# A change to a kernel

A Trainium2 kernel in raw Bass. Each change is traced through the code before it is run; then its result is given, and at the end why.

## The inputs

From the reference program:

~~~python
D_MODEL = 2048
BATCH = 1
SEQ = 512
DEPTH = 1
GRID_W = 64
CTX_LEN = 256
MLA_HEADS = 6
MLA_NOPE = 128
MLA_ROPE = 64
MLA_V = 128
MLA_Q_LORA = 512
MLA_KV_LORA = 256
ML_HEADS = 4
ML_DH = 192
ML_CHUNK = 64
ML_CONV = 3
NA_HEADS = 4
NA_DH = 128
NA_KR = 8
NA_KC = 16
D_FF = 256 * ((8 * D_MODEL // 3 + 255) // 256)
FFN_CONV = 3
ROPE_BASE = 10000.0
EPS = 1e-6
Q_BLOCK = 128
N_MOD = 6
MLA_W = MLA_HEADS * MLA_V
ML_W = ML_HEADS * ML_DH
NA_W = NA_HEADS * NA_DH
D_MIX = MLA_W + ML_W + NA_W
IN_SIZES = (MLA_Q_LORA, MLA_KV_LORA, MLA_ROPE, ML_W, ML_W, ML_W, ML_W, 2 * ML_HEADS, 2 * ML_HEADS, NA_W, NA_W, NA_W)
D_IN = sum(IN_SIZES)
IN_OFFSETS = tuple(sum(IN_SIZES[:i + 1]) for i in range(len(IN_SIZES) - 1))
kernel_name = 'hybrid_mla_mlstm_natten_convffn_dit'
_drawn_inputs = setup_inputs
def setup_inputs(seed: int = 0) -> dict:
    key = jax.random.key(seed)
    ks = jax.random.split(key, 25)
    f32 = jnp.float32
    L = DEPTH
    def nrm(i, shape, scale):
        return jax.random.normal(ks[i], shape, f32) * scale
    return {
        'x': nrm(0, (BATCH, SEQ, D_MODEL), 1.0),
        'c': nrm(1, (BATCH, D_MODEL), 1.0),
        'ctx': nrm(2, (BATCH, CTX_LEN, D_MODEL), 1.0),
        'c_ctx': nrm(3, (D_MODEL,), 1.0),
        'ada_w': nrm(4, (L, D_MODEL, N_MOD * D_MODEL), 0.5 * D_MODEL ** -0.5),
        'ada_b': nrm(5, (L, N_MOD * D_MODEL), 0.02),
        'norm1_g': 1.0 + nrm(6, (L, D_MODEL), 0.02),
        'norm2_g': 1.0 + nrm(7, (L, D_MODEL), 0.02),
        'w_in': nrm(8, (L, D_MODEL, D_IN), D_MODEL ** -0.5),
        'mla_q_norm': 1.0 + nrm(9, (L, MLA_Q_LORA), 0.02),
        'mla_kv_norm': 1.0 + nrm(10, (L, MLA_KV_LORA), 0.02),
        'mla_w_uq': nrm(11, (L, MLA_Q_LORA, MLA_HEADS * (MLA_NOPE + MLA_ROPE)), MLA_Q_LORA ** -0.5),
        'mla_w_uk': nrm(12, (L, MLA_KV_LORA, MLA_HEADS * MLA_NOPE), MLA_KV_LORA ** -0.5),
        'mla_w_uv': nrm(13, (L, MLA_KV_LORA, MLA_HEADS * MLA_V), MLA_KV_LORA ** -0.5),
        'ml_conv_w': nrm(14, (L, ML_CONV, 2 * ML_W), ML_CONV ** -0.5),
        'ml_conv_b': nrm(15, (L, 2 * ML_W), 0.02),
        'ml_i_bias': nrm(16, (L, 2, ML_HEADS), 0.1),
        'ml_f_bias': jnp.linspace(3.0, 6.0, ML_HEADS, dtype=f32) + nrm(17, (L, 2, ML_HEADS), 0.1),
        'na_rpb': nrm(18, (L, NA_HEADS, 2 * NA_KR - 1, 2 * NA_KC - 1), 0.1),
        'w_out': nrm(19, (L, D_MIX, D_MODEL), D_MIX ** -0.5),
        'ffn_w_up': nrm(20, (L, D_MODEL, 2 * D_FF), D_MODEL ** -0.5),
        'ffn_conv_w': nrm(21, (L, FFN_CONV, 2 * D_FF), FFN_CONV ** -0.5),
        'ffn_conv_b': nrm(22, (L, 2 * D_FF), 0.02),
        'ffn_w_down': nrm(23, (L, D_FF, D_MODEL), D_FF ** -0.5),
        'final_norm_g': 1.0 + nrm(24, (D_MODEL,), 0.02),
    }
def setup_inputs(seed=0):
    import zlib
    import numpy as np
    out = dict(_drawn_inputs(seed))
    spreads = {}
    factors = {'ctx': 3.367,
     'ada_b': 2.983,
     'norm1_g': 8.0,
     'norm2_g': 8.0,
     'mla_q_norm': 8.0,
     'mla_kv_norm': 8.0,
     'mla_w_uq': 3.843,
     'mla_w_uk': 4.146,
     'ml_conv_w': 2.955,
     'ml_conv_b': 64.0,
     'ml_i_bias': 28.896,
     'na_rpb': 8.0,
     'ffn_conv_b': 8.0,
     'final_norm_g': 8.212}
    for name, (base, spread) in spreads.items():
        noise = np.random.default_rng([zlib.crc32(name.encode()), seed]).standard_normal(out[name].shape)
        drawn = base * np.exp(spread * noise) if base else spread * noise
        out[name] = __import__('jax').numpy.asarray(drawn.astype(out[name].dtype))
    for name, factor in factors.items():
        out[name] = (out[name] * factor).astype(out[name].dtype)
    return out
~~~

## The kernel

This version passes the check below. Parts that the changes do not touch are left out, as marked.

~~~python
from contextlib import ExitStack
import concourse.bass as bass
from concourse import mybir
F32 = mybir.dt.float32
F32R = mybir.dt.float32r
ACT = mybir.ActivationFunctionType
ALU = mybir.AluOpType
AX_X = mybir.AxisListType.X
P = 128
DM, SEQ, CTX = 2048, 512, 256
TOK = SEQ + CTX
KT = DM // P
GRID_W = 64
ROWS = SEQ // GRID_W
MLA_H, NOPE, ROPE, MLA_V, Q_LORA, KV_LORA = 6, 128, 64, 128, 512, 256
ML_H, ML_D = 4, 192
ML_W = ML_H * ML_D
HALF = ML_D // 2
NA_H, NA_D, NA_KR, NA_KC = 4, 128, 8, 16
NA_W = NA_H * NA_D
# ... lines 21 to 25 left out
NA_SCALE = float(NA_D) ** -0.5
ML_SCALE = float(ML_D) ** -0.5
EPS = 1e-6
NEG = -1e30
QT = SEQ // P
# ... lines 31 to 37 stand in the diff
O_QL, O_KV, O_KR, O_MQ, O_MK, O_MV, O_MO, O_I, O_F, O_NQ, O_NK, O_NV = OFF[:-1]
def _tiles(at, width):
    return [at + P * n for n in range(width // P)]
BOTH = _tiles(O_KV, KV_LORA) + [None] + _tiles(O_NK, NA_W) + _tiles(O_MK, ML_W) + _tiles(O_MV, ML_W) + _tiles(O_NV, NA_W)
LAT = _tiles(O_QL, Q_LORA) + _tiles(O_MQ, ML_W) + _tiles(O_MO, ML_W) + _tiles(O_NQ, NA_W)
# ... lines 43 to 46 left out
LATER = BOTH[NFB:] + LAT[1:]
CONV = _tiles(O_MQ, ML_W) + _tiles(O_MK, ML_W)
VALS = _tiles(O_MV, ML_W) + _tiles(O_NV, NA_W)
V_COLS = P * len(VALS)
def kind_of(col):
    if col in CONV:
# ... lines 53 to 58 stand in the diff
VU = [u for u, kind in enumerate(KINDS) if kind == "value"]
def row_of(col):
    return P * IN_TILES.index(col)
R_KR = P * IN_TILES.index(None)
R_GATE = R_KR + ROPE
# ... lines 64 to 68 left out
    def at(self, name, shape, offset, dt=F32):
        per = 4
        for n in shape[1:]:
            per *= n
        assert offset + per <= self.size, (name, offset, per)
        return self.nc.alloc_sbuf_tensor_at(name, shape, dt, offset=self.base + offset)
# ... lines 75 to 77 left out
T_X = 142976
QG_AT = 139264
SUMS_AT = 137216
def build_program(nc, A, out):
    outer = ExitStack()
    with outer:
        def sb(name, shape, dt=F32, ctx=outer):
            return ctx.enter_context(nc.sbuf_tensor(name, shape, dt))
        def ps(name, shape, ctx):
            return ctx.enter_context(nc.psum_tensor(name, shape, F32))
        def sem(name):
            return outer.enter_context(nc.semaphore(name))
        proj = nc.dram_tensor("proj", [NI * P, TOK], F32, kind="Internal").ap()
        mix = nc.dram_tensor("mix", [DM, SEQ], F32, kind="Internal").ap()
        vtok = nc.dram_tensor("vtok", [TOK, V_COLS], F32, kind="Internal").ap()
# ... lines 93 to 103 left out
        lat = dict(wq=ground.at("a_w_uq", [P, Q_LORA // P, MLA_H * (NOPE + ROPE)], RING_F),
# ... lines 105 to 107 left out
                   w_ld=sem("a_weights_loaded"), q_ld=sem("a_q_loaded"), k_ld=sem("a_kv_loaded"), qg_ok=sem("a_q_g_done"),
                   sq_ok=sem("a_square_done"), qs_ok=sem("a_q_square_summed"))
        early = dict(x_hi=ground.at("x_hi", [P, KT, SEQ], T_X, F32R), x_lo=ground.at("x_lo", [P, KT, SEQ], T_X + 32768, F32R),
# ... lines 111 to 117 left out
        def front_sem(name):
            spent.append(front.enter_context(nc.semaphore(name)))
# ... lines 120 to 123 left out
def stage_front(nc, A, sb, ps, sem, pool_sem, proj, vtok, ones, eps, mod, bias_ada, g1col, g2col, gfcol, sc_ffn, lat):
    HB = KT // 2
    RING = 6
    NF = NFB + 1
    ORDER = (0, 2, 1, 3, 4)
    ends = []
    with ExitStack() as ctx:
# ... lines 131 to 139 left out
        st = [sb(f"i_stage{s}", [P, TOK], F32, ctx) for s in range(2)]
# ... lines 141 to 148 left out
        pt = [ps(f"i_ps{s}", [P, 1024], ctx) for s in range(2)]
# ... lines 150 to 185 left out
        w_ld = [sem(f"i_w_loaded{s}") for s in range(2)]
# ... lines 187 to 190 left out
        ps_ok = [sem(f"i_psum_read{s}") for s in range(2)]
# ... lines 192 to 194 left out
        tv_ok = sem("i_vals_turned")
# ... lines 196 to 198 left out
        stored = [sem(f"i_stored{s}") for s in range(2)]
# ... lines 200 to 203 left out
        turn = sem("i_ada_turned")
        mod_ok = sem("i_mod_done")
        REST = NI - NF
        PAIRS = REST // 2
        MID = (NB - NFB) // 2
        slot_free, done, last = [], [0, 0], [None, None]
# ... lines 210 to 217 left out
        with nc.Block() as block:
# ... lines 219 to 295 left out
            def take(act, u):
                s, slot, w = u % 2, (u + NF) % 2, width_of(u)
                act.wait_ge(mm_ok, u + 1)
                act.wait_ge(*slot_free[u + NF])
                if KINDS[u] == "conv":
                    c = CONV.index(LATER[u])
                    if u == CONVS[0]:
# ... lines 303 to 308 stand in the diff
            def give(act, u):
                s, slot, w = u % 2, (u + NF) % 2, width_of(u)
                if u - 1 in VU:
                    n = VU.index(u - 1)
                    act.wait_ge(tv_ok, n + 1)
                    if n >= 1:
                        act.wait_ge(v_st, 16 * n)
                    nc.scalar.activation(vs[:, :, :].rearrange("p k c -> p (k c)"),
                                         px[:, 2 * (n % 2):2 * (n % 2) + 2, :].rearrange("p a c -> p (a c)")[:, 0:TOK],
                                         ACT.Copy).then_inc(vt_ok, 1)
# ... lines 319 to 346 left out
            def _(act):
# ... lines 348 to 358 left out
                nc.scalar.activation(rstd[:, 0:SEQ], px[:, 0, :], ACT.Sqrt, bias=eps[:, 0:1],
                                     scale=1.0 / DM).then_inc(rt, 1)
                nc.scalar.activation(rstd[:, SEQ:TOK], px[:, 1, 0:CTX], ACT.Sqrt, bias=eps[:, 0:1],
                                     scale=1.0 / DM).then_inc(rt, 1)
# ... lines 363 to 644 left out
SM_AT = 58368
# ... lines 646 to 649 left out
NSM_AT = 80128
LOADED = (MLA_H * MLA_V + ML_W) // P
# ... lines 652 to 654 left out
def stage_mix(nc, A, sb, ps, sem, proj, vtok, mix, ones, eps, front, spent, ends, lat, early):
    rrow = nc.dram_tensor("rrow", [2 * ML_H, KEYT, SEQ], F32, kind="Internal").ap()
    em = nc.dram_tensor("em", [2 * ML_H, SEQ], F32, kind="Internal").ap()
    with ExitStack() as ctx:
        ident = sb("m_ident", [P, P], F32, ctx)
        ccol = sb("l_ccol", [P, KEYT, 36], F32, ctx)
        rqs = sb("a_q_scale", [P, QT], F32, ctx)
        whole = sb("m_arena", [P, ARENA // 4], F32, ctx)
        arena = Arena(nc, nc.sbuf_base - ARENA, ARENA)
        ml = dict(q=arena.at("l_q", [HALF, 2 * ML_H, SEQ], ML_AT),
                  k=arena.at("l_k", [HALF, 2 * ML_H, TOK], ML_AT + 16384),
                  og=arena.at("l_o", [HALF, 2 * ML_H, SEQ], ML_AT + 40960),
                  v=arena.at("l_v", [P, KEYT, 2 * ML_H, P], ML_AT + 57344),
                  causal=arena.at("l_causal", [P, 2, P], RING_AT + 4096 * SLOTS_R),
                  pick=arena.at("l_pick", [P, P], RING_AT + 4096 * SLOTS_R + 1024),
# ... lines 670 to 677 stand in the diff
def stage_mla(nc, A, arena, ps, sem, proj, ones, eps, ident, rqs, rows_st, front, spent, ends, ml, lat):
    ccol, rrow, em = ml["ccol"], ml["rrow"], ml["em"]
    wq, ql, kl, gq, gk = (lat[n] for n in ("wq", "ql", "kl", "gq", "gk"))
    w_ld, q_ld, k_ld = (lat[n] for n in ("w_ld", "q_ld", "k_ld"))
    QK, KK = Q_LORA // P, KV_LORA // P
    HD = NOPE + ROPE
# ... lines 684 to 694 left out
    rope = arena.at("a_rope", [P, 2, TOK], 88064)
# ... lines 696 to 728 left out
    r_ok = sem("l_r_rows_ready")
    ct = sem("l_c_turned")
    ce = sem("l_c_read")
    JOBS = [("qn", h) for h in range(MLA_H)] + [("qr", i) for i in range(PAIR)] + \
# ... lines 733 to 955 left out
def stage_heads(nc, A, arena, ps, sem, proj, vtok, mix, ident, ones, rqs, rows_st, mla, ml, na, early):
    with ExitStack() as ctx:
        banks = ps("m_banks", [P, 8, SEQ], ctx)
        def bank(a, n=1):
            return banks[:, a:a + n, :].rearrange("p a t -> p (a t)")
        q_n, q_r, k_n, k_r, v = mla
        def mla_score(mm, s, h, t):
            half = slice(ROPE * (h % 2), ROPE * (h % 2) + ROPE)
            for a, b in ((0, SEQ), (SEQ, TOK)):
# ... lines 965 to 988 stand in the diff
                sp.wait_ge(rows_st, 64)
                for dst, at, w in ((ml["q"], O_MQ, SEQ), (ml["k"], O_MK, TOK), (ml["og"], O_MO, SEQ)):
                    r = row_of(at)
                    sp.dma_start(dst[:, :, :], proj[r:r + ML_W, 0:w].rearrange("(a p) t -> p a t", p=HALF)).then_inc(ml_ld, 16)
                for kt in range(KEYT):
                    sp.dma_start(ml["v"][:, kt, :, 0:HALF], vtok[kt * P:(kt + 1) * P, 0:ML_W].rearrange("p (a c) -> p a c", c=HALF)
                                 ).then_inc(ml_ld, 16)
                sp.dma_start(ml["causal"][:, :, :], A["causal"]).then_inc(two.c_ld, 16)
                sp.dma_start(ml["pick"][:, :], A["pick"]).then_inc(two.c_ld, 16)
                for n in range(SLOTS_R):
                    two.load_rows(sp, n)
                sp.wait_ge(one.o_ok, MLA_H)
                sp.wait_ge(one.oe_ok, MLA_H)
                two.load_floors(sp)
# ... lines 1003 to 1016 stand in the diff
                        two.put(sp, n // KEYT - 2, mix)
# ... lines 1018 to 1031 stand in the diff
            def _(pe):
                def to_mlstm(u):
                    if u == 0:
                        pe.wait_ge(ml_ld, 16 * (3 + KEYT))
                        pe.wait_ge(one.e_ok, one.UNITS)
                    two.score(pe, u)
                one.tensor(pe, to_mlstm)
                pe.wait_ge(one.oe_ok, MLA_H)
                two.tensor(pe)
                def after(u):
                    if u == 1:
                        two.turn_floors(pe)
                    if u in (2, 3):
# ... lines 1045 to 1059 stand in the diff
                        dve.wait_ge(early["hi_ok"], 1)
                        nc.vector.tensor_tensor(w_lo[:, :, :], w_raw[:, :, :], w_hi[:, :, :].bitcast(F32),
                                                ALU.subtract).then_inc(early["lo_ok"], 1)
                    if u >= 12:
                        for k in range(2 * (u - 12), min(2 * (u - 12) + 2, LOW_EARLY)):
                            dve.wait_ge(early["mh_ok"], k + 1)
# ... lines 1066 to 1073 stand in the diff
                one.gpsimd(pool)
# ... lines 1075 to 1085 stand in the diff
                        two.added(pool, ML_H - 1)
                        two.gated(pool, ML_H - 1)
                three.gpsimd(pool, after)
            @block.scalar
            def _(act):
                def head_out(h):
                    if h >= 2:
                        act.wait_ge(one.stored[h % 2], 16 * (h // 2))
                    nc.scalar.activation(one.o[h % 2][:, :], bank(6), ACT.Copy).then_inc(one.oe_ok, 1)
                    act.wait_ge(one.oe_ok, h + 1)
                    act.dma_start(mix[h * P:(h + 1) * P, :], one.o[h % 2][:, :]).then_inc(one.stored[h % 2], 16)
                def drain(u):
                    two.weights(act, u)
                one.scalar(act, head_out, drain)
                two.scalar(act)
                for n in range(2):
                    act.wait_ge(one.stored[n], 16 * (MLA_H // 2))
# ... lines 1103 to 1109 stand in the diff
                        nc.scalar.activation(w_hi[:, :, :], w_raw[:, :, :], ACT.Copy).then_inc(early["hi_ok"], 1)
                    if u >= 11:
                        for k in range(3 * (u - 11), min(3 * (u - 11) + 3, LOADED)):
                            if k == 0:
                                act.wait_ge(mix_ld[0], 16)
# ... lines 1115 to 1124 stand in the diff
    at += 3072 * lag
    pn = [arena.at(f"{tag}_normed{n}", [P, TOK], at + 3072 * n) for n in range(lag)]
    at += 3072 * lag
    pT = [arena.at(f"{tag}_probT{n}", [P, KEYT, SEQ], at + 12288 * n) for n in range(2)]
# ... lines 1129 to 1140 stand in the diff
    r_ok = sem(f"{tag}_inv_done")
    n_ok = sem(f"{tag}_normed")
    t_ok = sem(f"{tag}_turned")
    ta_ok = sem(f"{tag}_turned_read_act")
# ... lines 1145 to 1158 stand in the diff
            mm.then_inc(o_ok, 1)
# ... lines 1160 to 1172 stand in the diff
                pe.wait_ge(n_ok, w + 1)
                if w >= 1:
                    pe.wait_ge(ta_ok, w)
                    pe.wait_ge(tv_ok, w)
                for k in range(KEYT):
                    mm = nc.tensor.transpose(t_ps[:, k * P:(k + 1) * P], pn[w % lag][:, k * P:(k + 1) * P], ident[:, :])
                mm.then_inc(t_ok, 1)
# ... lines 1180 to 1186 stand in the diff
            if h >= 2:
                dve.wait_ge(o_ok, h - 1)
            nc.vector.tensor_copy(pT[h % 2][:, 4:KEYT, t * P:(t + 1) * P],
                                  t_ps[:, 4 * P:KEYT * P].rearrange("p (k q) -> p k q", q=P)).then_inc(tv_ok, 1)
# ... lines 1191 to 1240 stand in the diff
            if h >= 2:
                act.wait_ge(o_ok, h - 1)
            nc.scalar.activation(pT[h % 2][:, 0:4, t * P:(t + 1) * P],
                                 t_ps[:, 0:4 * P].rearrange("p (k q) -> p k q", q=P), ACT.Copy).then_inc(ta_ok, 1)
        def out(h):
            act.wait_ge(o_ok, h + 1)
            head_out(h)
        def turn_and_out(u):
            turned(u - lag)
# ... lines 1250 to 1271 stand in the diff
    ORDER = ORDER_R
    UNITS = ML_H * KEYT
    SLOTS = SLOTS_R
    AHEAD = 3
    q, k, og, v = ml["q"], ml["k"], ml["og"], ml["v"]
# ... lines 1277 to 1281 left out
    DEN = slice(HALF, P)
    s_ps = [bank(n) for n in range(3)]
    o_ps = [[bank(3 + 2 * d + n) for n in range(2)] for d in range(2)]
    b_ps = bank(7)
    def lat_widths(st):
# ... lines 1287 to 1301 stand in the diff
    bc_ok = sem("g_inv_spread")
    cd_ok = sem("g_den_columns")
    ci_ok = sem("g_column_inv")
    rcol = arena.at("g_column_inv_at", [P, 2 * QT], WORK_AT + 12288)
    h_ok = sem("g_scaled")
    ha_ok = sem("g_head_added")
    hg_ok = f.hg_ok = sem("g_head_gated")
    stored = f.stored = sem("g_stored")
    def load_rows(sp, n):
        h, st, s = n // KEYT, ORDER[n % KEYT], n % SLOTS
        if n >= SLOTS:
            sp.wait_ge(v_ok, n - SLOTS + 1)
        at = 0
        for d in (1, 0):
            w = SEQ if st >= QT else lat_widths(st)[1 - d]
            t0 = st * P if st < QT and d == 0 else 0
            src = bass.AP(rrow.tensor, ((ML_H * d + h) * KEYT + st) * SEQ + t0, [[0, P], [1, w]])
# ... lines 1319 to 1322 left out
    def put(sp, h, mix):
        sp.wait_ge(hg_ok, 2 * (h + 1))
        r = MLA_H * MLA_V + h * ML_D
        sp.dma_start(mix[r:r + ML_D, :].rearrange("(a p) t -> p a t", p=HALF), ho[:, :, :]).then_inc(stored, 16)
# ... lines 1327 to 1360 left out
        h, st, s = n // KEYT, ORDER[n % KEYT], n % SLOTS
# ... lines 1362 to 1366 left out
        at = 0
# ... lines 1368 to 1372 left out
    def scalar(act):
        def read_sums(h):
            act.wait_ge(v_ok, KEYT * (h + 1))
            if h >= 1:
                act.wait_ge(ha_ok, 2 * h)
            for d in range(2):
                for n in range(2):
                    nc.scalar.activation(num[:, 2 * d + n, :], o_ps[d][n], ACT.Copy).then_inc(oe_ok, 1)
        weights(act, AHEAD - 1)
        for n in range(UNITS):
            if n + AHEAD < UNITS:
                weights(act, n + AHEAD)
            if n % KEYT == KEYT - 1:
                read_sums(n // KEYT)
# ... lines 1387 to 1451 left out
    def score(pe, n):
        h, st = n // KEYT, ORDER[n % KEYT]
        if n >= 3:
            pe.wait_ge(a_ok, products_done(n - 3))
        for a in range(2):
            mm = nc.tensor.matmul(s_ps[n % 3], k[:, 2 * h + a, st * P:(st + 1) * P], q[:, 2 * h + a, :],
                                  start=(a == 0), stop=(a == 1))
        mm.then_inc(s_ok, 1)
# ... lines 1460 to 1474 left out
    def tensor(pe):
        def values(n):
            h, i = n // KEYT, n % KEYT
            st, s = ORDER[i], n % SLOTS
            pe.wait_ge(a_ok, products_done(n))
            for d in range(2):
                for a in range(2):
                    if i == 0 and h >= 1:
                        pe.wait_ge(oe_ok, 4 * (h - 1) + 2 * d + a + 1)
                    if st >= QT:
                        to, frm = slice(0, SEQ), slice(SEQ * (1 - d), SEQ * (2 - d))
                    else:
                        w1, w0 = lat_widths(st)
                        to, frm = (slice(st * P, SEQ), slice(w1, w1 + w0)) if d == 0 else (slice(0, w1), slice(0, w1))
                    mm = nc.tensor.matmul(o_ps[d][a][:, to], v[:, st, 2 * h + a, :], ring[s][:, frm], start=(i == 0),
                                          stop=(i == KEYT - 1), skip_group_check=True)
            mm.then_inc(v_ok, 1)
        for n in range(UNITS):
            if n + 2 < UNITS:
                score(pe, n + 2)
            if n == 0:
                pe.wait_ge(z_ok, 1)
            values(n)
            if n == KEYT:
                pe.wait_ge(z_ok, 2)
                pe.wait_ge(c_ld, 32)
            h, i = n // KEYT - 1, n % KEYT
            if h >= 0 and i in (2, 3):
                spread(pe, h, i - 2)
    f.load_rows, f.load_floors, f.put, f.weights, f.finish = load_rows, load_floors, put, weights, finish
    f.added, f.gated = added, gated
    f.score, f.spread, f.turn_floors = score, spread, turn_floors
    f.tensor, f.vector, f.gpsimd, f.scalar = tensor, vector, gpsimd, scalar
    return f
def stage_tail(nc, A, out, ground, ps, sem, ones, eps, mod, sc_ffn, gfcol, early):
    PLAIN = 4
    PAIRS = FT - PLAIN
    HK = KT // 2
# ... lines 1513 to 1515 left out
    with ExitStack() as ctx:
# ... lines 1517 to 1535 left out
        x_hi, x_lo, x_raw = early["x_hi"], early["x_lo"], early["x_raw"]
# ... lines 1537 to 1544 left out
        pt = [ps(f"f_ps{s}", [P, SEQ], ctx) for s in range(2)]
        pb = [ps(f"f_late_ps{s}", [P, SEQ], ctx) for s in range(2)]
        pf = [ps(f"f_first_ps{s}", [P, SEQ], ctx) for s in range(2)]
        pn = [ps(f"f_pn{n}", [P, SEQ], ctx) for n in range(2)]
# ... lines 1549 to 1559 left out
        w_ld = [early["w_ld"], sem("f_w_loaded1")]
# ... lines 1561 to 1590 left out
        stored = sem("f_stored")
        F0 = KT
        HALF_T = SEQ // 2
        EARLY, LATE = slice(0, HALF_T), slice(HALF_T, SEQ)
# ... lines 1595 to 1598 left out
        bank = [[pt[0], pt[1], pb[0]], [pb[1], pf[0], pf[1]]]
# ... lines 1600 to 1683 left out
                def turn(i, par):
                    sp.wait_ge(bl_ok, split_by(i, 6))
                    load_blocks(i + 2, par)
                    put_u(i + PLAIN, par)
# ... lines 1688 to 1933 left out
                def turn(i, par, r):
                    if not (isinstance(i, int) and i == 0):
                        opening(i, par, r)
                    closing(i, par, r)
# ... lines 1938 to 2122 left out
                def low(n):
                    k, at, f = item(n)
                    dve.wait_ge(hh, n + 1)
                    nc.vector.scalar_tensor_tensor(x_lo[:, k, at], f, mod[:, 3 * KT + k, 0:1],
                                                   x_hi[:, k, at].bitcast(F32), ALU.add, ALU.subtract).then_inc(hl, 1)
# ... lines 2128 to 2229 left out
                def turn(i, par, r):
                    if not (isinstance(i, int) and i == 0):
                        opening(i, par, r)
                    closing(i, par, r)
# ... lines 2234 to 2424 left out
    def at(col):
        if col is None:
            part = np.concatenate([w_in[0][:, O_KR:O_KR + ROPE], w_in[0][:, O_I:O_I + 4 * ML_H]], axis=1)
            return np.concatenate([part, np.zeros((DM, P - part.shape[1]), part.dtype)], axis=1)
        return w_in[0][:, col:col + P]
# ... lines 2430 to 2436 left out
        "w_out": tiled(w_out[0]),
# ... lines 2438 to 2454 left out
def constants():
    import numpy as np
    t = np.arange(SEQ)
    inv = 10000.0 ** (-np.arange(ROPE // 4, dtype=np.float32) / (ROPE // 4))
    ang = np.concatenate([(t // GRID_W)[:, None] * inv, (t % GRID_W)[:, None] * inv], axis=1).astype(np.float32).T
    rope = np.zeros((ROPE, 2, TOK), np.float32)
# ... lines 2461 to 2470 stand in the diff
    for n in range(4):
# ... lines 2472 to 2478 stand in the diff
    import concourse.bacc as bacc
    from concourse.bass_utils import run_bass_kernel_spmd
    arrays = layouts(**{n: np.asarray(v) for n, v in inputs.items()})
    nc = bacc.Bacc("TRN2", target_bir_lowering=False, num_devices=1)
    A = {n: nc.dram_tensor(f"in_{n}", v.shape, mybir.dt.from_np(v.dtype), kind="ExternalInput").ap()
# ... lines 2484 to 2488 left out
~~~

## The check

Each version is built for the chip and then run in the instruction-level simulator with its race detector on. The run must end, and the outputs must be finite and agree with the reference within bounds. A version can fail by a data race, a semaphore race, a deadlock, NaN or inf, wrong values, a read of memory that it has not written, or a refusal by the build. The simulator fills memory that was never written with NaN and refuses most reads of bytes that still belong to an earlier tile.

## Change 1, to the kernel above

~~~diff
--- before.py
+++ after.py
@@ -31,7 +31,13 @@
 KEYT = TOK // P
 RPB_W = 128
 RPB_C0 = GRID_W - 1 - (NA_KC - 1)
-SLAB_R = 2 * ROWS - 2
+NA_QC, NA_WC = GRID_W // QT, 2 * NA_KC
+NA_LOC = ROWS * NA_WC
+NA_KEYS = NA_LOC + CTX
+NA_FROM = (0, 8, 24, 32)
+NA_KIND = (0, 1, 1, 2)
+NA_EXT = NA_WC + 16
+NA_ROWS = 2 * ROWS * (NA_H - 1) + ROWS
 OFF = [0]
 for _n in (Q_LORA, KV_LORA, ROPE, ML_W, ML_W, ML_W, ML_W, 2 * ML_H, 2 * ML_H, NA_W, NA_W, NA_W):
     OFF.append(OFF[-1] + _n)
@@ -53,6 +59,8 @@
         return "conv"
     if col in VALS:
         return "value"
+    if col in _tiles(O_NQ, NA_W):
+        return "window"
     return "gate" if col in _tiles(O_MO, ML_W) else "plain"
 KINDS = [kind_of(col) for col in LATER]
 CONVS = [u for u, kind in enumerate(KINDS) if kind == "conv"]
@@ -303,6 +311,10 @@
                         act.wait_ge(cw_ld, 16)
                     nc.scalar.activation(st[slot][:, 0:w], pt[s][:, 0:w], ACT.Identity, bias=cw[:, c, 3:4],
                                          scale=cw[:, c, 1:2]).then_inc(mid_ok, 1)
+                elif KINDS[u] == "window":
+                    nc.scalar.activation(st[slot][:, 0:SEQ].rearrange("p (b r c) -> p r b c", r=ROWS, b=QT),
+                                         pt[s][:, 0:SEQ].rearrange("p (r b c) -> p r b c", r=ROWS, b=QT), ACT.Copy,
+                                         scale=NA_SCALE).then_inc(ps_ok[s], 1)
                 else:
                     nc.scalar.activation(st[slot][:, 0:w], pt[s][:, 0:w], ACT.Sigmoid if KINDS[u] == "gate" else ACT.Copy
                                          ).then_inc(ps_ok[s], 1)
@@ -670,8 +682,11 @@
                   ring=[arena.at(f"g_ring{n}", [P, 1024], RING_AT + 4096 * n) for n in range(SLOTS_R)],
                   ccol=ccol, rrow=rrow, em=em)
         na = dict(q=arena.at("n_q", [P, NA_H, SEQ], 0), k=arena.at("n_k", [P, NA_H, TOK], 8192),
-                  v=arena.at("n_v", [P, KEYT, NA_W], 20480), slab=arena.at("n_slab", [P, NA_H, SLAB_R, GRID_W], 32768),
-                  win=arena.at("n_window", [P, GRID_W], 47104))
+                  slab=arena.at("n_slab", [P, NA_H, 3, ROWS, NA_WC], 20480),
+                  ext=arena.at("n_slab_wide", [P, NA_ROWS, NA_EXT], 32768),
+                  win=arena.at("n_window", [P, 3, NA_WC], 43520),
+                  vw=arena.at("n_v_windows", [P, QT, 2, NA_W], NSM_AT + 28928),
+                  vc=arena.at("n_v_context", [P, CTX // P, NA_W], NSM_AT + 45312))
         rows_st = sem("l_rows_stored")
         mla = stage_mla(nc, A, arena, ps, sem, proj, ones, eps, ident, rqs, rows_st, front, spent, ends, ml, lat)
         stage_heads(nc, A, arena, ps, sem, proj, vtok, mix, ident, ones, rqs, rows_st, mla, ml, na, early)
@@ -965,24 +980,22 @@
                 mm(s[:, a:b], q_n[:, h, t * P:(t + 1) * P], k_n[:, h, a:b], start=True, stop=False)
                 last = mm(s[:, a:b], q_r[half, h // 2, t * P:(t + 1) * P], k_r[half, a:b], start=False, stop=True)
             return last
-        def na_score(mm, s, h, t):
-            for a, b in ((0, SEQ), (SEQ, TOK)):
-                last = mm(s[:, a:b], na["q"][:, h, t * P:(t + 1) * P], na["k"][:, h, a:b], start=True, stop=True)
-            return last
-        def na_bias(h, t):
-            return na["slab"][:, h, 2 * t:2 * t + ROWS, :].rearrange("p r c -> p (r c)")[:, ::-1]
         x_hi, x_lo, x_raw = early["x_hi"], early["x_lo"], early["x_raw"]
         w_hi, w_lo, w_raw = early["w_hi"], early["w_lo"], early["raw"]
         ml_ld = sem("l_operands_loaded")
         na_ld = sem("n2_loaded")
+        nv_ld = sem("n2_values_loaded")
         nb_ld = sem("n2_bias_loaded")
         bb = sem("n2_bias_masked")
         mix_ld = [sem(f"o_mix_loaded{n}") for n in range(2)]
-        one = softmax(nc, arena, SM_AT, sem, "a", MLA_H, mla_score, v, lambda t: rqs[:, t:t + 1], None, ident, 2,
+        one = softmax(nc, arena, SM_AT, sem, "a", MLA_H, mla_score, v, lambda t: rqs[:, t:t + 1], ident, 2,
                       [bank(0, 2), bank(2, 2)], bank(4, 2), bank(6))
         two = mlstm(nc, arena, sem, ml, bank, ident, ones)
-        three = softmax(nc, arena, NSM_AT, sem, "c", NA_H, na_score, na["v"], NA_SCALE, na_bias, ident, 3,
-                        [bank(0, 2), bank(3, 2)], bank(5, 2), bank(2))
+        three = windows(nc, arena, NSM_AT, sem, na, ident, [bank(0), bank(1), bank(3)], [bank(5), bank(6)], [bank(2), bank(4)])
+        def by_block(ap):
+            return ap.rearrange("p (r b c) -> p r b c", r=ROWS, b=QT)
+        def from_block(ap):
+            return ap.rearrange("p (b r c) -> p r b c", r=ROWS, b=QT)
         with nc.Block() as block:
             @block.sync
             def _(sp):
@@ -1003,14 +1016,11 @@
                 parts = [(na["q"][:, :, :], proj[row_of(O_NQ):row_of(O_NQ) + NA_W, 0:SEQ].rearrange("(a p) t -> p a t", p=P), na_ld)]
                 parts += [(na["k"][:, 2 * n:2 * n + 2, :], proj[row_of(O_NK) + 2 * n * P:row_of(O_NK) + (2 * n + 2) * P, :].rearrange(
                     "(a p) t -> p a t", p=P), na_ld) for n in range(2)]
-                parts += [(na["v"][:, 2 * n:2 * n + 2, :], vtok.rearrange("(k p) c -> p k c", p=P)[:, 2 * n:2 * n + 2, ML_W:V_COLS],
-                           na_ld) for n in range(3)]
-                parts.append((na["win"][:, :], A["window"], nb_ld))
-                for h in range(NA_H):
-                    for r in range(2):
-                        src = bass.AP(A["rpb"].tensor, (h * 2 * ROWS + 1 + r) * RPB_W + 1,
-                                      [[1, GRID_W], [RPB_W, SLAB_R], [1, GRID_W]])
-                        parts.append((na["slab"][GRID_W * r:GRID_W * (r + 1), h, :, :], src, nb_ld))
+                parts.append((na["win"][:, :, :], A["window"], nb_ld))
+                for r in range(ROWS):
+                    src = bass.AP(A["rpb"].tensor, (1 + r) * RPB_W + GRID_W + 1 - NA_WC,
+                                  [[1, NA_QC], [RPB_W, NA_ROWS], [1, NA_EXT]])
+                    parts.append((na["ext"][NA_QC * r:NA_QC * (r + 1), :, :], src, nb_ld))
                 for n in range(SLOTS_R, two.UNITS):
                     two.load_rows(sp, n)
                     if n % KEYT == 4 and n // KEYT >= 2:
@@ -1018,14 +1028,23 @@
                     if n >= SLOTS_R + 1:
                         for dst, src, s in parts[2 * (n - SLOTS_R - 1):2 * (n - SLOTS_R)]:
                             sp.dma_start(dst, src).then_inc(s, 16)
+                sp.wait_ge(two.s_ok, two.UNITS)
+                sp.wait_ge(two.hg_ok, 2 * (ML_H - 2))
+                for b in range(QT):
+                    for i in range(4):
+                        src = bass.AP(vtok.tensor, (GRID_W * i + NA_FROM[b]) * V_COLS + ML_W,
+                                      [[V_COLS, NA_WC], [4 * GRID_W * V_COLS, 2], [1, NA_W]])
+                        sp.dma_start(na["vw"][NA_WC * i:NA_WC * (i + 1), b, :, :], src).then_inc(nv_ld, 16)
+                sp.dma_start(na["vc"][:, :, :], vtok[SEQ:TOK, ML_W:V_COLS].rearrange("(k p) c -> p k c", p=P)).then_inc(nv_ld, 16)
                 two.put(sp, ML_H - 2, mix)
-                two.put(sp, ML_H - 1, mix)
-                sp.dma_start(w_raw[:, :, :], A["w_out"][0:1, :, :, :].rearrange("o p k m -> (o p) k m")).then_inc(early["w_ld"], 16)
+                sp.wait_ge(two.v_ok, two.UNITS)
                 sp.wait_ge(one.stored[0], 16 * (MLA_H // 2))
                 sp.wait_ge(one.stored[1], 16 * (MLA_H // 2))
                 rows = mix.rearrange("(k p) t -> p k t", p=P)
                 half = MLA_H * MLA_V // P
                 sp.dma_start(x_raw[:, 0:half, :], rows[:, 0:half, :]).then_inc(mix_ld[0], 16)
+                two.put(sp, ML_H - 1, mix)
+                sp.dma_start(w_raw[:, :, :], A["w_out"][0:1, :, :, :].rearrange("o p k m -> (o p) k m")).then_inc(early["w_ld"], 16)
                 sp.wait_ge(two.stored, 16 * ML_H)
                 sp.dma_start(x_raw[:, half:LOADED, :], rows[:, half:LOADED, :]).then_inc(mix_ld[1], 16)
             @block.tensor
@@ -1045,15 +1064,15 @@
                         two.spread(pe, ML_H - 1, u - 2)
                 def ready(u):
                     if u == 0:
-                        pe.wait_ge(na_ld, 16 * 6)
-                    if u == 1:
+                        pe.wait_ge(na_ld, 16 * 3)
+                    if u == 2:
                         pe.wait_ge(two.oe_ok, 4 * ML_H)
-                three.tensor(pe, None, after, ready)
+                three.tensor(pe, after, ready, lambda: pe.wait_ge(nv_ld, 16 * (4 * QT + 1)))
             @block.vector
             def _(dve):
                 one.vector(dve)
                 two.vector(dve)
-                dve.wait_ge(bb, NA_H)
+                dve.wait_ge(bb, 3 * NA_H)
                 def after(u):
                     two.finish(dve, u)
                     if u == 11:
@@ -1066,8 +1085,8 @@
                             nc.vector.tensor_tensor(x_lo[:, k, :], x_raw[:, k, :], x_hi[:, k, :].bitcast(F32),
                                                     ALU.subtract).then_inc(early["ml_ok"], 1)
                 def head_low(h):
-                    nc.vector.tensor_tensor(x_lo[:, LOADED + h, :], bank(2), x_hi[:, LOADED + h, :].bitcast(F32),
-                                            ALU.subtract).then_inc(three.ol_ok, 1)
+                    nc.vector.tensor_tensor(by_block(x_lo[:, LOADED + h, :]), from_block(three.o_ps[h % 2]),
+                                            by_block(x_hi[:, LOADED + h, :].bitcast(F32)), ALU.subtract).then_inc(three.ol_ok, 1)
                 three.vector(dve, after, head_low)
             @block.gpsimd
             def _(pool):
@@ -1075,11 +1094,12 @@
                 pool.wait_ge(one.o_ok, MLA_H)
                 pool.wait_ge(one.oe_ok, MLA_H)
                 def slab():
-                    pool.wait_ge(nb_ld, 16 * (2 * NA_H + 1))
+                    pool.wait_ge(nb_ld, 16 * (ROWS + 1))
                     for a in range(NA_H):
-                        nc.gpsimd.tensor_tensor(na["slab"][:, a, :, :], na["slab"][:, a, :, :],
-                                                na["win"][:, :].unsqueeze(1).to_broadcast([P, SLAB_R, GRID_W]),
-                                                ALU.add).then_inc(bb, 1)
+                        for n in range(3):
+                            nc.gpsimd.tensor_tensor(na["slab"][:, a, n, :, :], na["ext"][:, 2 * ROWS * a:2 * ROWS * a + ROWS, 8 * n:8 * n + NA_WC],
+                                                    na["win"][:, n:n + 1, :].to_broadcast([P, ROWS, NA_WC]),
+                                                    ALU.add).then_inc(bb, 1)
                 two.gpsimd(pool, slab)
                 def after(u):
                     if u == 4:
@@ -1103,7 +1123,8 @@
                 def head_high(h):
                     if h == 0:
                         act.wait_ge(two.hg_ok, 2 * ML_H)
-                    nc.scalar.activation(x_hi[:, LOADED + h, :], bank(2), ACT.Copy).then_inc(three.oe_ok, 1)
+                    nc.scalar.activation(by_block(x_hi[:, LOADED + h, :]), from_block(three.o_ps[h % 2]), ACT.Copy
+                                         ).then_inc(three.oe_ok, 1)
                 def after(u):
                     if u == 10:
                         act.wait_ge(early["w_ld"], 16)
@@ -1115,10 +1136,10 @@
                             if k == MLA_H:
                                 act.wait_ge(mix_ld[1], 16)
                             nc.scalar.activation(x_hi[:, k, :], x_raw[:, k, :], ACT.Copy).then_inc(early["mh_ok"], 1)
-                three.scalar(act, head_high, None, after)
+                three.scalar(act, head_high, after)
 class Engines:
     pass
-def softmax(nc, arena, at, sem, tag, heads, score, v, scale, bias, ident, lag, s_ps, t_ps, o_ps):
+def softmax(nc, arena, at, sem, tag, heads, score, v, scale, ident, lag, s_ps, t_ps, o_ps):
     D = P
     UNITS = heads * QT
     pr = [arena.at(f"{tag}_prob{n}", [P, TOK], at + 3072 * n) for n in range(lag)]
@@ -1129,12 +1150,10 @@
     at += 24576
     mx, nm, rsum, rinv = (arena.at(f"{tag}_{n}", [P, UNITS], at + 96 * i) for i, n in enumerate(("max", "negmax", "sum", "inv")))
     at += 384
-    sc = [arena.at(f"{tag}_score{n}", [P, TOK], at + 3072 * n) for n in range(2)] if bias else None
     f = Engines()
     f.UNITS = UNITS
-    f.o = None if bias else [arena.at(f"{tag}_out{n}", [P, SEQ], at + 2048 * n) for n in range(2)]
+    f.o = [arena.at(f"{tag}_out{n}", [P, SEQ], at + 2048 * n) for n in range(2)]
     s_ok = sem(f"{tag}_scored")
-    b_ok = sem(f"{tag}_biased")
     mx_ok = sem(f"{tag}_max_done")
     nm_ok = sem(f"{tag}_negmax_done")
     e_ok = f.e_ok = sem(f"{tag}_exp_done")
@@ -1145,14 +1164,13 @@
     tv_ok = sem(f"{tag}_turned_read_dve")
     o_ok = f.o_ok = sem(f"{tag}_head_done")
     oe_ok = f.oe_ok = sem(f"{tag}_head_read")
-    ol_ok = f.ol_ok = sem(f"{tag}_head_low") if bias else None
-    f.stored = None if bias else [sem(f"{tag}_stored{n}") for n in range(2)]
-    def tensor(pe, drain=None, after=None, ready=None):
+    f.stored = [sem(f"{tag}_stored{n}") for n in range(2)]
+    def tensor(pe, drain):
         def values(h):
             pe.wait_ge(ta_ok, QT * (h + 1))
             pe.wait_ge(tv_ok, QT * (h + 1))
             if h >= 1:
-                pe.wait_ge(ol_ok if bias else oe_ok, h)
+                pe.wait_ge(oe_ok, h)
             for k in range(KEYT):
                 mm = nc.tensor.matmul(o_ps, v[:, k, h * D:(h + 1) * D], pT[h % 2][:, k, :],
                                       start=(k == 0), stop=(k == KEYT - 1))
@@ -1160,13 +1178,9 @@
         for u in range(UNITS + lag):
             if u < UNITS:
                 if u >= 2:
-                    pe.wait_ge(b_ok if bias else e_ok, u - 1)
-                if ready:
-                    ready(u)
+                    pe.wait_ge(e_ok, u - 1)
                 score(nc.tensor.matmul, s_ps[u % 2], u // QT, u % QT).then_inc(s_ok, 1)
-                if after:
-                    after(u)
-            elif drain:
+            else:
                 drain(u - UNITS)
             if u >= lag:
                 w = u - lag
@@ -1180,7 +1194,7 @@
                 if w % QT == 0 and w >= QT:
                     values(w // QT - 1)
         values(heads - 1)
-    def vector(dve, after=None, head_low=None):
+    def vector(dve):
         def turned(w):
             h, t = w // QT, w % QT
             dve.wait_ge(t_ok, w + 1)
@@ -1191,50 +1205,24 @@
         def inverse(u):
             dve.wait_ge(e_ok, u + 1)
             nc.vector.reciprocal(rinv[:, u:u + 1], rsum[:, u:u + 1]).then_inc(r_ok, 1)
-        def low(h):
-            dve.wait_ge(oe_ok, h + 1)
-            head_low(h)
         for u in range(UNITS + lag):
             if u < UNITS:
                 dve.wait_ge(s_ok, u + 1)
-                if bias:
-                    if u >= 2:
-                        dve.wait_ge(e_ok, u - 1)
-                    nc.vector.scalar_tensor_tensor(sc[u % 2][:, 0:SEQ], s_ps[u % 2][:, 0:SEQ], scale,
-                                                   bias(u // QT, u % QT), ALU.mult, ALU.add).then_inc(mx_ok, 1)
-                    nc.vector.tensor_scalar(sc[u % 2][:, SEQ:TOK], s_ps[u % 2][:, SEQ:TOK], scale, None,
-                                            ALU.mult).then_inc(b_ok, 1)
-                    dve.wait_ge(mx_ok, u + 1)
-                    dve.wait_ge(b_ok, u + 1)
-                    nc.vector.tensor_reduce(nm[:, u:u + 1], sc[u % 2][:, :], AX_X, ALU.max,
-                                            negate=True).then_inc(nm_ok, 1)
-                else:
-                    nc.vector.tensor_reduce(mx[:, u:u + 1], s_ps[u % 2][:, 0:TOK], AX_X, ALU.max).then_inc(mx_ok, 1)
-                    dve.wait_ge(mx_ok, u + 1)
-                    nc.vector.tensor_scalar(nm[:, u:u + 1], mx[:, u:u + 1], scale(u % QT), -1.0, ALU.mult,
-                                            ALU.mult).then_inc(nm_ok, 1)
-                if after:
-                    after(u)
-            if lag == 3 and 1 <= u <= UNITS:
-                inverse(u - 1)
+                nc.vector.tensor_reduce(mx[:, u:u + 1], s_ps[u % 2][:, 0:TOK], AX_X, ALU.max).then_inc(mx_ok, 1)
+                dve.wait_ge(mx_ok, u + 1)
+                nc.vector.tensor_scalar(nm[:, u:u + 1], mx[:, u:u + 1], scale(u % QT), -1.0, ALU.mult,
+                                        ALU.mult).then_inc(nm_ok, 1)
             if u >= lag:
-                w = u - lag
-                turned(w)
-                if head_low and w % QT == 1 and w > QT:
-                    low(w // QT - 1)
-            if lag == 2 and u < UNITS:
+                turned(u - lag)
+            if u < UNITS:
                 inverse(u)
-        if head_low:
-            low(heads - 1)
-    def gpsimd(pool, after=None):
+    def gpsimd(pool):
         for u in range(UNITS):
             pool.wait_ge(r_ok, u + 1)
             if u >= lag:
                 pool.wait_ge(t_ok, u - lag + 1)
             nc.gpsimd.tensor_scalar(pn[u % lag][:, :], pr[u % lag][:, :], rinv[:, u:u + 1], None, ALU.mult).then_inc(n_ok, 1)
-            if after:
-                after(u)
-    def scalar(act, head_out, drain=None, after=None):
+    def scalar(act, head_out, drain):
         def turned(w):
             h, t = w // QT, w % QT
             act.wait_ge(t_ok, w + 1)
@@ -1250,22 +1238,148 @@
             if (u - lag) % QT == 1 and u - lag > QT:
                 out((u - lag) // QT - 1)
         for u in range(UNITS + lag):
-            if lag == 3 and u >= lag:
-                turn_and_out(u)
             if u < UNITS:
                 act.wait_ge(nm_ok, u + 1)
                 if u >= lag:
                     act.wait_ge(n_ok, u - lag + 1)
-                src, k = (sc[u % 2][:, :], 1.0) if bias else (s_ps[u % 2][:, 0:TOK], scale(u % QT))
-                nc.scalar.activation(pr[u % lag][:, :], src, ACT.Exp, bias=nm[:, u:u + 1], scale=k,
+                nc.scalar.activation(pr[u % lag][:, :], s_ps[u % 2][:, 0:TOK], ACT.Exp, bias=nm[:, u:u + 1], scale=scale(u % QT),
                                      accum_out=rsum[:, u:u + 1]).then_inc(e_ok, 1)
-            elif drain:
+            else:
                 drain(u - UNITS)
-            if lag == 2 and u >= lag:
+            if u >= lag:
                 turn_and_out(u)
-            if u < UNITS and after:
+        out(heads - 1)
+    f.tensor, f.vector, f.gpsimd, f.scalar = tensor, vector, gpsimd, scalar
+    return f
+def windows(nc, arena, at, sem, na, ident, s_ps, t_ps, o_ps):
+    D, LAG = P, 3
+    UNITS = NA_H * QT
+    KT_N = NA_KEYS // P
+    LOC_T = NA_LOC // P
+    pr = [arena.at(f"c_prob{n}", [P, NA_KEYS], at + 2048 * n) for n in range(LAG)]
+    pn = [arena.at(f"c_normed{n}", [P, NA_KEYS], at + 6144 + 2048 * n) for n in range(LAG)]
+    pT = [arena.at(f"c_probT{n}", [P, KT_N, SEQ], at + 12288 + 8192 * n) for n in range(2)]
+    nm, rsum, rinv = (arena.at(f"c_{n}", [P, UNITS], at + 28672 + 64 * i) for i, n in enumerate(("negmax", "sum", "inv")))
+    q, k, vw, vc, slab = na["q"], na["k"], na["vw"], na["vc"], na["slab"]
+    f = Engines()
+    f.o_ps = o_ps
+    s_ok = sem("c_scored")
+    b_ok = sem("c_biased")
+    nm_ok = sem("c_negmax_done")
+    e_ok = sem("c_exp_done")
+    r_ok = sem("c_inv_done")
+    n_ok = sem("c_normed")
+    t_ok = sem("c_turned")
+    ta_ok = sem("c_turned_read_act")
+    tv_ok = sem("c_turned_read_dve")
+    o_ok = sem("c_head_done")
+    oe_ok = f.oe_ok = sem("c_head_read")
+    ol_ok = f.ol_ok = sem("c_head_low")
+    def tensor(pe, after, ready, values_loaded):
+        def score(u):
+            h, b = u // QT, u % QT
+            if u >= len(s_ps):
+                pe.wait_ge(e_ok, u - len(s_ps) + 1)
+            ready(u)
+            s = s_ps[u % len(s_ps)]
+            mine = q[:, h, b * P:(b + 1) * P]
+            near = k[:, h, 0:SEQ].rearrange("p (r c) -> p r c", c=GRID_W)[:, :, NA_FROM[b]:NA_FROM[b] + NA_WC]
+            nc.tensor.matmul(s[:, 0:NA_LOC].rearrange("p (r c) -> p r c", c=NA_WC), mine, near, start=True, stop=True)
+            nc.tensor.matmul(s[:, NA_LOC:NA_KEYS], mine, k[:, h, SEQ:TOK], start=True, stop=True).then_inc(s_ok, 1)
+        def turn(w):
+            pe.wait_ge(n_ok, w + 1)
+            if w >= 2:
+                pe.wait_ge(ta_ok, w - 1)
+                pe.wait_ge(tv_ok, w - 1)
+            for n in range(KT_N):
+                mm = nc.tensor.transpose(t_ps[w % 2][:, n * P:(n + 1) * P], pn[w % LAG][:, n * P:(n + 1) * P], ident[:, :])
+            mm.then_inc(t_ok, 1)
+        def values(h):
+            pe.wait_ge(ta_ok, QT * (h + 1))
+            pe.wait_ge(tv_ok, QT * (h + 1))
+            if h >= 2:
+                pe.wait_ge(ol_ok, h - 1)
+            o, p, at = o_ps[h % 2], pT[h % 2], slice(h * D, (h + 1) * D)
+            for n in range(LOC_T, KT_N):
+                nc.tensor.matmul(o, vc[:, n - LOC_T, at], p[:, n, :], start=(n == LOC_T), stop=False, skip_group_check=True)
+            for b in range(QT):
+                mine = slice(b * P, (b + 1) * P)
+                for n in range(LOC_T):
+                    mm = nc.tensor.matmul(o[:, mine], vw[:, b, n, at], p[:, n, mine], start=False, stop=(n == LOC_T - 1),
+                                          skip_group_check=True)
+            mm.then_inc(o_ok, 1)
+        for u in range(UNITS + LAG):
+            if u < UNITS:
+                score(u)
                 after(u)
-        out(heads - 1)
+            if u >= LAG:
+                turn(u - LAG)
+                if (u - LAG) % QT == 0 and u - LAG >= QT:
+                    if u - LAG == QT:
+                        values_loaded()
+                    values((u - LAG) // QT - 1)
+        values(NA_H - 1)
+    def vector(dve, after, head_low):
+        def turned(w):
+            h, b = w // QT, w % QT
+            dve.wait_ge(t_ok, w + 1)
+            if h >= 2:
+                dve.wait_ge(o_ok, h - 1)
+            nc.vector.tensor_copy(pT[h % 2][:, LOC_T:KT_N, b * P:(b + 1) * P],
+                                  t_ps[w % 2][:, LOC_T * P:KT_N * P].rearrange("p (k q) -> p k q", q=P)).then_inc(tv_ok, 1)
+        def low(h):
+            dve.wait_ge(oe_ok, h + 1)
+            head_low(h)
+        for u in range(UNITS + LAG):
+            if u < UNITS:
+                s, kind = s_ps[u % len(s_ps)], NA_KIND[u % QT]
+                dve.wait_ge(s_ok, u + 1)
+                nc.vector.tensor_tensor(s[:, 0:NA_LOC], s[:, 0:NA_LOC], slab[:, u // QT, kind, :, :].rearrange("p r c -> p (r c)")[:, ::-1],
+                                        ALU.add).then_inc(b_ok, 1)
+                dve.wait_ge(b_ok, u + 1)
+                nc.vector.tensor_reduce(nm[:, u:u + 1], s[:, 0:NA_KEYS], AX_X, ALU.max, negate=True).then_inc(nm_ok, 1)
+                after(u)
+            if 1 <= u <= UNITS:
+                dve.wait_ge(e_ok, u)
+                nc.vector.reciprocal(rinv[:, u - 1:u], rsum[:, u - 1:u]).then_inc(r_ok, 1)
+            if u >= LAG:
+                w = u - LAG
+                turned(w)
+                if w % QT == 1 and w > QT:
+                    low(w // QT - 1)
+        low(NA_H - 1)
+    def gpsimd(pool, after):
+        for u in range(UNITS):
+            pool.wait_ge(r_ok, u + 1)
+            if u >= LAG:
+                pool.wait_ge(t_ok, u - LAG + 1)
+            nc.gpsimd.tensor_scalar(pn[u % LAG][:, :], pr[u % LAG][:, :], rinv[:, u:u + 1], None, ALU.mult).then_inc(n_ok, 1)
+            after(u)
+    def scalar(act, head_high, after):
+        def turned(w):
+            h, b = w // QT, w % QT
+            act.wait_ge(t_ok, w + 1)
+            if h >= 2:
+                act.wait_ge(o_ok, h - 1)
+            nc.scalar.activation(pT[h % 2][:, 0:LOC_T, b * P:(b + 1) * P],
+                                 t_ps[w % 2][:, 0:LOC_T * P].rearrange("p (k q) -> p k q", q=P), ACT.Copy).then_inc(ta_ok, 1)
+        def out(h):
+            act.wait_ge(o_ok, h + 1)
+            head_high(h)
+        for u in range(UNITS + LAG):
+            if u >= LAG:
+                w = u - LAG
+                turned(w)
+                if w % QT == 1 and w > QT:
+                    out(w // QT - 1)
+            if u < UNITS:
+                act.wait_ge(nm_ok, u + 1)
+                if u >= LAG:
+                    act.wait_ge(n_ok, u - LAG + 1)
+                nc.scalar.activation(pr[u % LAG][:, :], s_ps[u % len(s_ps)][:, 0:NA_KEYS], ACT.Exp, bias=nm[:, u:u + 1], scale=1.0,
+                                     accum_out=rsum[:, u:u + 1]).then_inc(e_ok, 1)
+                after(u)
+        out(NA_H - 1)
     f.tensor, f.vector, f.gpsimd, f.scalar = tensor, vector, gpsimd, scalar
     return f
 def mlstm(nc, arena, sem, ml, bank, ident, ones):
@@ -1287,15 +1401,15 @@
         return ((st + 1) * P, SEQ - st * P)
     f = Engines()
     f.UNITS = UNITS
+    f.s_ok, f.v_ok = sem("g_scored"), sem("g_unit_done")
     c_ld = f.c_ld = sem("g_consts_loaded")
     e_ld = sem("g_floors_loaded")
     r_ld = [sem(f"g_rows_loaded{n}") for n in range(SLOTS)]
     z_ok = sem("g_zeroed")
     mk_ok = sem("g_masked")
     w_ok = sem("g_weight_done")
-    s_ok = sem("g_scored")
+    s_ok, v_ok = f.s_ok, f.v_ok
     a_ok = sem("g_weighted_done")
-    v_ok = sem("g_unit_done")
     oe_ok = f.oe_ok = sem("g_sums_read")
     d_ok = sem("g_den_step")
     i_ok = sem("g_inv_done")
@@ -2461,10 +2575,11 @@
     rope[:, 0, SEQ:] = 1.0
     rope[:, 0, 0:SEQ] = np.concatenate([np.cos(ang)] * 2)
     rope[:, 1, 0:SEQ] = np.concatenate([-np.sin(ang), np.sin(ang)])
-    col = np.arange(GRID_W)
-    first = np.clip(col - NA_KC // 2, 0, GRID_W - NA_KC)[:, None]
-    inside = (col[None] >= first) & (col[None] < first + NA_KC)
-    window = np.where(inside, 0.0, NEG).astype(np.float32)
+    window = np.zeros((NA_QC, 3, NA_WC), np.float32)
+    for b, n in enumerate(NA_KIND):
+        first = np.clip(np.arange(NA_QC) + b * NA_QC - NA_KC // 2, 0, GRID_W - NA_KC)[:, None]
+        col = (NA_FROM[b] + np.arange(NA_WC))[None, ::-1]
+        window[:, n] = np.where((col >= first) & (col < first + NA_KC), 0.0, NEG)
     q, k = np.arange(P)[:, None], np.arange(P)[None]
     causal = np.stack([np.where(k <= q, 0.0, NEG), np.where(k >= q, 0.0, NEG)], axis=1)
     pick2 = np.zeros((P, 2), np.float32)
@@ -2472,7 +2587,7 @@
         pick2[32 * n, 0] = pick2[32 * n + 1, 1] = 1.0
     pick = np.zeros((P, P), np.float32)
     pick[HALF] = 1.0
-    return {"ident": np.eye(P, dtype=np.float32), "rope": np.concatenate([rope] * 2), "window": np.concatenate([window] * 2)[:, ::-1],
+    return {"ident": np.eye(P, dtype=np.float32), "rope": np.concatenate([rope] * 2), "window": np.concatenate([window] * ROWS),
             "causal": causal.astype(np.float32), "pick": pick, "pick2": pick2}
 def kernel(**inputs):
     import numpy as np
~~~

### Trace

1. The hunks, in order.
   - Constants: QC=16, WC=32, LOC=256, KEYS=512, EXT=48, ROWS count 56. `SLAB_R` goes.
   - Front: a new kind "window" scales and permutes the NQ tiles.
   - `na`: new `slab`, `ext`, `win`, `vw`, `vc`.
   - Heads: `nv_ld`; `windows` on banks 0,1,3 (scores), 5,6 (turned), 2,4 (outputs).
   - Sync: new loads; `x_raw` moves before the last `put`.
   - PE, DVE, Pool, ACT: counts and hooks change.
   - `softmax` loses its bias branch.
   - `mlstm` exposes `s_ok`, `v_ok`.
   - The window constant is rebuilt.

2. Space. `q` is 0–8192, `k` ends at 20480. `slab` is 4·3·8·32·4=12288, ending at 32768. `ext` is 56·48·4=10752, ending at 43520. `win` adds 384, to 43904; the old window ended at 47360. From NSM_AT=80128, pr takes 6144, pn 6144, pT 16384, giving 28672; three 64-byte vectors end at 28864, under 28928. `vw` is 16384, ending at +45312; `vc` is 4096, ending at +49408. The old use ended at +49536. The new footprint lies inside the old one.

3. Query order. The front writes `"p (b r c) -> p r b c"` from `"p (r b c)"`, so block b, partition 16r+c, is the query at row r, column 16b+c. The scale is on q, so both local and context scores are scaled. `ps_ok[s]` is incremented once, as in the plain branch.

4. Do the windows cover every neighbour? `first = clip(col-8, 0, 48)`. Block 0 needs columns 0–22 of 0–31; block 1 needs 8–38 of 8–39; block 2 needs 24–54 of 24–55; block 3 needs 40–63 of 32–63. All covered, and eight rows equal NA_KR.

5. Bias indices. The removed form gave table row 8+qr−kr, column 64+qc−kc. Now `ext[16r+p, j, c]` is row 1+r+j, column 33+p+c. With the reversal, j=16a+7−kr and c=8n+31−kc, giving row 16a+8+r−kr and column 64+p+8n−kc. The needed shift 16b−FROM is 0,8,8,16, which is 8n for kinds 0,1,1,2. The largest row is 63 and column 95, inside 64 rows of 128. The mask uses the same reversed column, and blocks 1 and 2 write equal masks for kind 1. The values agree.

6. Value layout. `vw` partition 32i+j, tile n, reads token 64(i+4n)+FROM+j. Score key 32r+c in tile n has r=4n+i. They match. The context matmul writes all 512 columns with `start=True`, and every local matmul adds to a quarter. The Trainium skill's PSUM page says a first matmul clears bits over the whole bank; here only one per head does that, ahead of the additions. The two score matmuls both start in one bank, but neither needs later accumulation.

7. Load counts. `na_ld` gets 3 loads, waited at 48. `nb_ld` gets 1+8, waited at 144. `nv_ld` gets 16+1, waited at 272. `bb` gets 4·3, waited at 12. All are totals, so no partial count decides a wait.

8. Score slots. At u=0,1,2 banks 0,1,3 are written. mLSTM used 0–2 for scores, and `values(n)` waited `a_ok` for every unit on this PE queue, so their readers are done. Bank 3 awaits `two.oe_ok` 16 at u=2. Trip 3 waits `e_ok` 1, trip 15 waits 13: the exponential that last read the slot. DVE adds in place, waits `b_ok`, then reduces; ACT waits `nm_ok`. The add has one PSUM and one SBUF input, which is legal.

9. Moving the `oe_ok` wait from u=1 to u=2 puts it after `two.turn_floors(pe)`. Does that write banks 3–6? The lines are left out. Banks 5 and 6 are first turned into at u=3 and u=4, after the wait.

10. Probability slots. `pr[u%3]` waits `n_ok` u−2; `pn[u%3]` waits `t_ok` u−2; turn w waits `ta_ok` and `tv_ok` w−1 to reuse its bank, so w=2 needs one reader pair and w=15 needs 14. pT for head 2 waits `o_ok` 1. `values(2)` waits `ol_ok` 1, and `head_low` waits `oe_ok`, so ACT and DVE take turns on the output bank.

11. The turned bank is read by two engines: ACT takes `t_ps[w % 2][:, 0:LOC_T * P]`, DVE columns 256–511 of the same bank. Nothing orders the two reads. Formerly the split at 4·P lay on a bank boundary. The Trainium skill's PSUM page counts even two reads by different engines on one bank and quadrant as a collision on the chip. The columns are disjoint and neither access writes, so no value depends on order; whether the simulator reports read against read is not shown. This stays the main open risk.

12. `vw` and `vc` land early. They wait `two.s_ok` 24 and `hg_ok` 4. If those bytes hold `l_q` or `l_k`, the last score matmul closes it. The exact ML_AT is left out. PE first reads them at w=4 behind `values_loaded()`.

13. `x_raw` now awaits `v_ok` 24 rather than the last gate. Its address is left out; ring or value bytes would be free then. Rows 0–767 of `mix` are complete by `one.stored`.

14. Deadlock? The value loads need `hg_ok` 4, met before the windows. SP then waits `hg_ok` 6 and 8; Pool gates the last head at u=4, which needs nothing from those later loads. PE needs `nv_ld` at u=7. ACT needs `hg_ok` 8 at `out(0)`, u=8, and `w_ld` at u=10, both downstream of u=4. `values(0)` at w=4 precedes `out(0)` at w=5. No cycle appears.

15. Softmax removal. For lag 2 the remaining order is the old unbiased branch: PE waits `e_ok`, DVE inverts after turning, ACT turns after the exponential. `drain` is always given. No remaining wait vanished.

16. Weighing. Indices, counts and slot reuse all close. The riskiest new access is the double read of one turned bank; its reuse is closed by `pe.wait_ge(ta_ok, w - 1)` and `pe.wait_ge(tv_ok, w - 1)`, and two reads cannot alter data. After it come the unseen addresses of steps 9, 12 and 13. The forecast is a pass, with a bank conflict as the likeliest alternative.

Verdict before the run: it passes the check (chance of passing: 66 in 100).

### Result

The version failed with a data race.

~~~text
PsumBankConflict: PSUM bank conflict (core 0): Activation READ(m_banks) and the earlier DVE READ(m_banks) both use PSUM bank 5, partitions 0-31, and nothing orders them: the earlier instruction is DVE instruction #552 and engine Activation is only synchronized with DVE instructions through #545.
Prior Instruction I-5643 : DVE TensorCopy wait:S[c_turned]>=1 out=[dt.float32@c_probT0_4257_set+1024:[[2048, 128], [512, 2], [1, 128]]] in=[dt.float32@m_banks_set+2816:[[4096, 128], [1, 256]]]  update:S[c_turned_read_dve]++1
Current Instruction I-6248 : ACT Activation wait:S[c_turned]>=1 out=[dt.float32@c_probT0_4257_set:[[2048, 128], [512, 2], [1, 128]]] in=[dt.float32@m_banks_set+2560:[[4096, 128], [1, 256]], 0, 1, 0] func=ActivationFunctionType.Copy  update:S[c_turned_read_act]++1
~~~

## Trying a fix

Step 11 found this. DVE `tensor_copy` #552 and the ACT copy, both after `c_turned` 1, read columns 256–511 and 0–255 of bank 5; ACT is synchronized only through DVE #545. A repair can order the two readers of every turn; bank 6 needs one too.

~~~diff
--- before.py
+++ after.py
@@ -1326,4 +1326,5 @@
             if h >= 2:
                 dve.wait_ge(o_ok, h - 1)
+            dve.wait_ge(ta_ok, w + 1)
             nc.vector.tensor_copy(pT[h % 2][:, LOC_T:KT_N, b * P:(b + 1) * P],
                                   t_ps[w % 2][:, LOC_T * P:KT_N * P].rearrange("p (k q) -> p k q", q=P)).then_inc(tv_ok, 1)
~~~

`ta_ok` reaches w+1 only when ACT has read turn w, and PE already waits for both readers, so each turned bank has one user at a time. ACT turns w at the top of trip w+3, needing only maxima DVE has finished, so no cycle appears; `out(0)` waits on Pool's work at u=4. The remaining risk is the left-out addresses of steps 12 and 13 and the bank of `turn_floors`, which this stop may have hidden. Chance of passing: 75 in 100.

The patched version passed the check.

The run confirms that `dve.wait_ge(ta_ok, w + 1)` closes the reported conflict and that nothing else stops the check; the patched version was not run on a chip. The wait cures the fault on both turned banks. DVE's copy now follows ACT's copy of the same turn, and with it whatever stands before that copy in ACT's queue, the work of `after` included. The forecast's "needing only maxima DVE has finished" is too narrow: ACT's `turned` also waits `t_ok` and, from head 2, `o_ok`, and `w_ld` precedes its later turns.

## Why change 1 failed

The deciding rule is on the Trainium skill's PSUM page: two engines may not touch one bank and quadrant at the same time, reads included. PE waits for both readers before it reuses the bank and before `values`, and neither wait orders the two readers against each other.

The old `softmax` took `bank(5, 2)` and split at `4 * P`, a bank boundary, which protected it.

On a chip (not run) the page measures ScalarE and VectorE reads colliding with an error and wrong data, so overlapping reads would do harm.

The trace in hindsight. Step 11 reached the exact place: "Nothing orders the two reads." It kept the finding as the main open risk but discounted it because "neither access writes, so no value depends on order".

That contradicts the rule the same step cites. The PSUM page reports read against read raising the error at disjoint columns, with readers mostly getting wrong data. Step 16's "two reads cannot alter data" is false for the same reason, and the PE waits it quotes order only reuse of the bank, not the two readers against each other. The patched version adds that missing order.

What was assumed is that a race needs a write. The result shows otherwise: it reports a PsumBankConflict between two reads as a data race. The check as printed does not mention bank conflicts, so the PSUM page was the evidence at hand. The printed constants settle the rest: `NA_KEYS` 512 makes one bank, and `LOC_T` 2 splits it in the middle.

The slot waits recounted in steps 8 and 10 hold.

To carry over. When a PSUM tile shrinks from two banks to one, check whether a split between ScalarE and VectorE readers still falls on a bank boundary. Two unordered reads of one bank and quadrant by different engines are a conflict even at disjoint columns.
